# A change to a kernel

A Trainium2 kernel in raw Bass. Each change is traced through the code before it is run; then its result is given, and at the end why.

## The inputs

From the reference program:

~~~python
D_MODEL = 1024
BATCH = 1
SEQ = 1024
DEPTH = 1
N_META = 16
D_MIX = D_MODEL
LRU_WIDTH = D_MIX // 2
LRU_HEADS = 8
LRU_HEAD_DIM = LRU_WIDTH // LRU_HEADS
LRU_CONV = 4
LRU_C = 8.0
MLA_HEADS = 8
QK_NOPE = 64
QK_ROPE = 32
QK_DIM = QK_NOPE + QK_ROPE
V_DIM = (D_MIX - LRU_WIDTH) // MLA_HEADS
Q_LORA = 256
KV_LORA = 128
ROPE_THETA = 10000.0
Q_BLOCK = 128
D_FF = 2816
FFN_CONV = 3
EPS = 1e-6
NEG_INF = -1e30
IN_COLS = 2 * LRU_WIDTH + Q_LORA + KV_LORA + QK_ROPE
kernel_name = "hymba_rglru_mla_convglu_encoder"
_drawn_inputs = setup_inputs
def setup_inputs(seed: int = 0) -> dict:
    key = jax.random.key(seed)
    ks = jax.random.split(key, 32)
    f32 = jnp.float32
    def nrm(k, shape, fan_in):
        return jax.random.normal(k, shape, f32) * (fan_in ** -0.5)
    def gain(k, shape):
        return 1.0 + 0.02 * jax.random.normal(k, shape, f32)
    L = DEPTH
    a0 = jax.random.uniform(ks[10], (L, 2, LRU_WIDTH), f32, 0.9, 0.999)
    return {
        "x": jax.random.normal(ks[0], (BATCH, SEQ, D_MODEL), f32),
        "meta_tokens": jax.random.normal(ks[1], (N_META, D_MODEL), f32),
        "norm_mix_g": gain(ks[2], (L, D_MODEL)),
        "w_in": nrm(ks[3], (L, D_MODEL, IN_COLS), D_MODEL),
        "conv_lru_w": nrm(ks[4], (L, LRU_CONV, LRU_WIDTH), LRU_CONV),
        "conv_lru_b": 0.01 * jax.random.normal(ks[5], (L, LRU_WIDTH), f32),
        "lru_w_a": nrm(ks[6], (L, 2, LRU_HEADS, LRU_HEAD_DIM, LRU_HEAD_DIM), LRU_HEAD_DIM),
        "lru_b_a": 0.1 * jax.random.normal(ks[7], (L, 2, LRU_WIDTH), f32),
        "lru_w_x": nrm(ks[8], (L, 2, LRU_HEADS, LRU_HEAD_DIM, LRU_HEAD_DIM), LRU_HEAD_DIM),
        "lru_b_x": 0.1 * jax.random.normal(ks[9], (L, 2, LRU_WIDTH), f32),
        "lru_lambda": jnp.log(a0) - jnp.log1p(-a0),
        "lru_gate_g": gain(ks[11], (L, LRU_WIDTH)),
        "q_latent_g": gain(ks[12], (L, Q_LORA)),
        "w_uq": nrm(ks[13], (L, Q_LORA, MLA_HEADS * QK_DIM), Q_LORA),
        "kv_latent_g": gain(ks[14], (L, KV_LORA)),
        "w_ukv": nrm(ks[15], (L, KV_LORA, MLA_HEADS * (QK_NOPE + V_DIM)), KV_LORA),
        "q_norm_g": gain(ks[16], (L, QK_DIM)),
        "k_norm_g": gain(ks[17], (L, QK_DIM)),
        "mla_out_g": gain(ks[18], (L, MLA_HEADS * V_DIM)),
        "w_out": nrm(ks[19], (L, D_MIX, D_MODEL), D_MIX),
        "norm_ffn_g": gain(ks[20], (L, D_MODEL)),
        "w_ffn_up": nrm(ks[21], (L, D_MODEL, 2 * D_FF), D_MODEL),
        "conv_ffn_w": nrm(ks[22], (L, FFN_CONV, D_FF), FFN_CONV),
        "conv_ffn_b": 0.01 * jax.random.normal(ks[23], (L, D_FF), f32),
        "w_ffn_down": nrm(ks[24], (L, D_FF, D_MODEL), D_FF),
    }
def setup_inputs(seed=0):
    import zlib
    import numpy as np
    out = dict(_drawn_inputs(seed))
    spreads = {}
    factors = {'lru_b_a': 4.846,
     'lru_b_x': 3.138,
     'lru_gate_g': 5.191,
     'q_latent_g': 5.53,
     'kv_latent_g': 3.043,
     'q_norm_g': 5.045,
     'k_norm_g': 5.48,
     'mla_out_g': 5.512,
     'norm_ffn_g': 5.176,
     'conv_ffn_b': 8.0}
    for name, (base, spread) in spreads.items():
        noise = np.random.default_rng([zlib.crc32(name.encode()), seed]).standard_normal(out[name].shape)
        drawn = base * np.exp(spread * noise) if base else spread * noise
        out[name] = __import__('jax').numpy.asarray(drawn.astype(out[name].dtype))
    for name, factor in factors.items():
        out[name] = (out[name] * factor).astype(out[name].dtype)
    return out
~~~

## The kernel

This version passes the check below. Parts that the changes do not touch are left out, as marked.

~~~python
from contextlib import ExitStack
import numpy as np
import concourse.bass as bass
from concourse import mybir
F32 = mybir.dt.float32
F32R = mybir.dt.float32r
ACT = mybir.ActivationFunctionType
ALU = mybir.AluOpType
AX = mybir.AxisListType
P = 128
D = 1024
KD = D // P
META = 16
SEQ = 1024
T = META + SEQ
XT = SEQ // P
# ... lines 17 to 22 left out
NOPE, ROPE = 64, 32
# ... lines 24 to 27 left out
NFF = FF // P
# ... lines 29 to 53 left out
def f32(ap):
    return ap.bitcast(F32)
# ... lines 56 to 62 left out
def split_products(nc, out, w_h, w_l, x_h, x_l, first, last):
    nc.tensor.matmul(out, w_h, x_h, start=first, stop=False)
    nc.tensor.matmul(out, w_h, x_l, start=False, stop=False)
    return nc.tensor.matmul(out, w_l, x_h, start=False, stop=last)
M_SMALL = 0
M_YL = 1400
# ... lines 69 to 87 left out
M_WR = M_XN + 2 * KD * T
# ... lines 89 to 98 left out
NQ, NKV = HEADS * QK, HEADS * (NOPE + VD)
# ... lines 100 to 102 left out
def front_phase(nc, place, con, yl, qk, v, bank, dram, sem):
# ... lines 104 to 106 left out
    w_h, w_raw, w_l = ([place(f"{name}{b}", M_WR + 2048 * b + o, (KD, P), dt) for b in range(3)]
# ... lines 108 to 113 left out
    A, X, W = ([place(f"lru_{name}{d}", M_LRU + T * (3 * d + i), (T,)) for d in range(2)]
# ... lines 115 to 150 left out
        return LOAD_CH if (kind, f) in (("x", 0), ("c", 0)) else CH
# ... lines 152 to 182 left out
    LOADS = [(META, 0)] + [(P, META + P * i) for i in range(XT)]
# ... lines 184 to 188 left out
    def rows(i):
# ... lines 190 to 275 left out
        for n, ts in PARTS:
# ... lines 277 to 283 left out
        for n, ts in PARTS:
# ... lines 285 to 299 left out
    def scalar(act):
        link = chain(act, sem["act_link"])
        def high_w(n):
            cols = ROPE if tiles[n][0] == "k" else P
            act.wait_ge(sem["w_in"][n % 3], 16 * (n // 3 + 1))
            nc.scalar.activation(w_h[n % 3][:, :, 0:cols], w_raw[n % 3][:, :, 0:cols], ACT.Copy).then_inc(sem["w_hi"], 1)
        def high_gw(f):
            act.wait_ge(sem["gw_in"], 16 * (f + 1))
            nc.scalar.activation(gw_h, gw_raw, ACT.Copy).then_inc(sem["gw_hi"], 1)
        def square_x(j):
            n, _ = LOADS[j]
# ... lines 311 to 315 left out
        def std_x(j):
            n, _ = LOADS[j]
            act.wait_ge(sem["x_var"], j + 1)
            nc.scalar.activation(x_ss[0:n, j:j + 1], x_ss[0:n, j:j + 1], ACT.Sqrt).then_inc(sem["x_std"], 1)
        def high_x(j):
            n, t0 = LOADS[j]
            act.wait_ge(sem["x_t"], j + 1)
            nc.scalar.activation(xn_h[:, :, t0:t0 + n], tp(j)[:, :, 0:n], ACT.Copy).then_inc(sem["x_hi"], 1)
# ... lines 324 to 332 left out
        def read_c(k, c):
# ... lines 334 to 338 left out
            nc.scalar.activation(c_h[:, k, c0:c0 + cn], x, ACT.Copy, scale=g).then_inc(sem["c_hi"], 1)
        def high_xc(f):
# ... lines 341 to 344 left out
            nc.scalar.activation(xc_h, xc[f % 2], ACT.Copy).then_inc(sem["xc_hi"], 1)
# ... lines 346 to 438 left out
        for n, ts in PARTS:
            nc.scalar.activation(psq[0:n, ts], st_ps[0:n, ts, 16:16 + ROPE], ACT.Square).then_inc(sem["pe_sq"], 1)
        for n, ts in PARTS:
            nc.scalar.activation(kpe[0:n, ts], st_ps[0:n, ts, 16:16 + ROPE], ACT.Copy).then_inc(sem["kpe_tm"], 1)
        act.wait_ge(sem["uq_in"], 16)
        nc.scalar.activation(uq_h, uq_raw, ACT.Copy).then_inc(sem["uq_hi"], 1)
        act.wait_ge(sem["ukv_in"], 16)
        nc.scalar.activation(ukv_h, ukv_raw, ACT.Copy).then_inc(sem["ukv_hi"], 1)
# ... lines 447 to 449 left out
        for n, ts in PARTS:
            nc.scalar.activation(r_kv[0:n, ts], r_kv[0:n, ts], ACT.Sqrt).then_inc(sem["kv_std"], 1)
# ... lines 452 to 473 left out
    def vector(dve):
        link = chain(dve, sem["dve_link"])
        def low_w(n):
            cols = ROPE if tiles[n][0] == "k" else P
            dve.wait_ge(sem["w_hi"], n + 1)
            nc.vector.tensor_tensor(w_l[n % 3][:, :, 0:cols], w_raw[n % 3][:, :, 0:cols], f32(w_h[n % 3][:, :, 0:cols]),
                                    ALU.subtract).then_inc(sem["w_lo"], 1)
        def low_gw(f):
            dve.wait_ge(sem["gw_hi"], f + 1)
            nc.vector.tensor_tensor(gw_l, gw_raw, f32(gw_h), ALU.subtract).then_inc(sem["gw_lo"], 1)
        def var_x(j):
            n, _ = LOADS[j]
# ... lines 486 to 488 left out
        def scale_x(j):
            n, _ = LOADS[j]
# ... lines 491 to 523 left out
        def low_c(k, c):
            c0, cn = chunk(("c", k, c))
            g = col("q_g", k) if k < 2 else col("kv_g", 0)
            dve.wait_ge(sem["c_hi"], c_units.index(("c", k, c)) + 1)
# ... lines 528 to 543 left out
        def low_xc(f):
            dve.wait_ge(sem["xc_hi"], f + 1)
            nc.vector.tensor_tensor(xc_l, xc[f % 2], f32(xc_h), ALU.subtract).then_inc(sem["xc_lo"], 1)
# ... lines 547 to 622 left out
        for n, ts in PARTS:
            nc.vector.tensor_scalar(r_kv[0:n, ts], st_ps[0:n, ts, 2], 1.0 / KVL, EPS, ALU.mult, ALU.add)\
              .then_inc(sem["kv_var"], 1)
        for p, (n, ts) in enumerate(PARTS):
# ... lines 627 to 631 left out
        for n, ts in PARTS:
# ... lines 633 to 635 left out
        nc.vector.tensor_tensor(uq_l, uq_raw, f32(uq_h), ALU.subtract).then_inc(sem["uq_lo"], 1)
        gate_out(1)
        dve.wait_ge(sem["ukv_hi"], 1)
        nc.vector.tensor_tensor(ukv_l, ukv_raw, f32(ukv_h), ALU.subtract).then_inc(sem["ukv_lo"], 1)
# ... lines 640 to 642 left out
        for n, ts in PARTS:
            nc.vector.reciprocal(r_kv[0:n, ts], r_kv[0:n, ts]).then_inc(sem["kv_rstd"], 1)
# ... lines 645 to 659 left out
        def sum_q(i):
            st = stat[0:rows(i), i % 2]
            dve.wait_ge(sem["q_squares"], i + 1)
            nc.vector.tensor_reduce(st[:, 16:24], qsq[0:rows(i)], AX.X, ALU.add).then_inc(sem["q_summed"], 1)
        def sum_k(i):
            st = stat[0:rows(i), i % 2]
            dve.wait_ge(sem["k_squares"], i + 1)
            nc.vector.tensor_reduce(st[:, 24:32], ksq[0:rows(i)], AX.X, ALU.add).then_inc(sem["k_summed"], 1)
# ... lines 668 to 704 left out
    def tensor(pe):
        def free_bank(u):
            n = at_unit[u]
            before = last_user(bank_no[n], n)
            if before:
                wait_read(pe, before)
            elif bank_no[n] >= 4:
                pe.wait_ge(sem["x_lo"], NL)
        def transpose_x(j):
            n, _ = LOADS[j]
# ... lines 715 to 734 left out
        def gate_products(f):
            pe.wait_ge(sem["gw_lo"], f + 1)
            pe.wait_ge(sem["xc_lo"], f + 1)
            for u in units_of("G", f):
                _, _, d, w, c = u
# ... lines 740 to 766 left out
        for kind, f in order:
# ... lines 768 to 779 left out
        for i in range(NT):
# ... lines 781 to 785 left out
            for b in range(2):
                cols = slice(b * NQ // 2, (b + 1) * NQ // 2)
# ... lines 788 to 797 left out
            for b in range(2):
                cols = slice(b * NKV // 2, (b + 1) * NKV // 2)
# ... lines 800 to 803 left out
M_YM = M_2
# ... lines 805 to 807 left out
PAIRS = XT // 2
NB = 7
PC = NB * (KD // 2) * P
M_XH = M_YL
M_H = M_XH + PAIRS * PC
M_R1 = M_H + XT * D
M_XL = M_YM + (KD // 2) * (SEQ + 2) - 2 * PC
# ... lines 815 to 817 left out
BLOCKS = ("b11", "b21", "b22", "t1", "t3", "t2", "t4")
def norm_maps(place):
    x_h, x_l = (place(name, at, (PAIRS, NB, D // 2), F32R) for name, at in (("x_hi", M_XH), ("x_lo", M_XL)))
# ... lines 821 to 824 left out
def attention_out_phase(nc, place, con, qk, v, yl, ym, res_t, x_h, x_l, up_raw, s_h, s_l, halo, bank, dram, sem):
# ... lines 826 to 884 left out
    def before(j):
# ... lines 886 to 892 left out
        return sum(HIGH.get(i[0], 0) for i in jobs[:number[j]])
# ... lines 894 to 905 left out
    def rows(g):
        return P if g % SLOTS < XT else META
    G = HEADS * SLOTS
    def recip_row(eng, h):
# ... lines 910 to 912 left out
        eng.dma_start(dram["recip"].rearrange("(a b) -> a b", b=XT), rs).then_inc(sem["recip_row"], 16)
# ... lines 914 to 916 left out
        eng.dma_start(rb, dram["recip"].unsqueeze(0).broadcast_to([VD, SEQ])).then_inc(sem["recip_in"], 16)
# ... lines 918 to 966 left out
    GROUPS = [("M", 0), ("M", 1), ("A", 0), ("B", 0), ("A", 1), ("B", 1)]
# ... lines 968 to 1020 left out
    def sync(sp):
        for h in range(HEADS):
            if h == END:
                sp.wait_ge(sem["ysum"], 4)
                for k in range(4):
                    sp.dma_start(raw_of(k), dram["w_out"][P * k:P * k + P, 0:half]).then_inc(sem["wo_a"][k], 16)
# ... lines 1027 to 1036 left out
            if h == END:
                sp.wait_ge(sem["side_done"], number[("tm", END)] + 1)
                for i in range(4):
                    sp.dma_start(res_t[:, i, :], dram["x_tm"][P * i:P * i + P, :]).then_inc(sem["res_a"], 16)
            if h:
                recip_row(sp, h - 1)
        for i in range(4, XT):
            sp.dma_start(res_t[:, i, :], dram["x_tm"][P * i:P * i + P, :]).then_inc(sem["res_b"], 16)
        sp.wait_ge(sem["s_done"], SLOTS * END)
        for k in range(LF, KD):
            sp.wait_ge(sem["wo_lo"], k - LF + 1)
            sp.dma_start(raw0[k % 4], dram["w_out"][P * k:P * k + P, 0:half]).then_inc(sem["wo_a"][k % 4], 16)
        sp.wait_ge(sem["s_done"], G)
        for k in range(LF):
            sp.dma_start(raw1[k], dram["w_out"][P * k:P * k + P, half:]).then_inc(sem["wo_in"][k], 16)
# ... lines 1052 to 1054 left out
        for k in range(LF, KD):
            sp.dma_start(raw1[k], dram["w_out"][P * k:P * k + P, half:]).then_inc(sem["wo_a"][k - LF], 16)
        sp.dma_start(hm, dram["meta_tm"][META - 2:META, :]).then_inc(sem["res_in"], 16)
        sp.dma_start(fg, dram["ffn_g"]).then_inc(sem["res_in"], 16)
        sp.wait_ge(sem["wo_lo"], 2 * KD)
        sp.dma_start(up_raw[:, 0, :], dram["w_up"][0, 0]).then_inc(sem["up_in"][0], 16)
        sp.wait_ge(sem["wo_mm"], upto("M", XT))
        for b in range(1, 4):
            sp.dma_start(up_raw[:, b, :], dram["w_up"][0, b]).then_inc(sem["up_in"][b], 16)
    def gpsimd(pool):
# ... lines 1065 to 1077 left out
        for kind, j in ORDER:
            pieces = y_pieces(kind, j)
            for m, (y, high, low_part) in enumerate(pieces):
                pool.wait_ge(sem["y_hi"], y_count(kind, j) - len(pieces) + m + 1)
                nc.gpsimd.tensor_tensor(low_part, y, f32(high), ALU.subtract).then_inc(sem["y_lo"], 1)
    def square_h(act, t):
# ... lines 1084 to 1088 left out
        elif t >= 2:
            p = t // 2 - 1
            act.wait_ge(sem["hn_t"], NB * p + (5 if t % 2 else 2))
# ... lines 1092 to 1097 left out
    def high_h(act, n):
# ... lines 1099 to 1104 left out
        nc.scalar.activation(piece(x_h, n), block_ps(n), ACT.Copy).then_inc(sem["hn_hi"], 1)
    def scalar(act):
        def job(j):
# ... lines 1108 to 1128 left out
            elif kind == "r":
                if h:
                    act.wait_ge(sem["row_in"], 16 * h)
                nc.scalar.activation(r_row, side[0:XT, 0:P], ACT.Copy, scale=-1.0).then_inc(sem["side_read_act"], 1)
# ... lines 1133 to 1147 left out
        def split_y(kind, j):
            if j >= 2:
                act.wait_ge(sem["wo_mm"], j - 1 if kind == "L" else upto("B", j - 2))
            for y, high, _ in y_pieces(kind, j):
                nc.scalar.activation(high, y, ACT.Copy).then_inc(sem["y_hi"], 1)
        def split_w(m):
# ... lines 1154 to 1159 left out
            nc.scalar.activation(wo(m // KD, k)[0], raw_of(m), ACT.Copy, scale=g).then_inc(sem["wo_hi"], 1)
# ... lines 1161 to 1193 left out
        for h, s in steps:
# ... lines 1195 to 1197 left out
            if h >= 1 and s == 2:
# ... lines 1199 to 1201 left out
                nc.scalar.activation(o_sb[0:VD + 2], o_ps[0:VD + 2], ACT.Copy).then_inc(sem["o_read"], 1)
# ... lines 1203 to 1265 left out
    def vector(dve):
# ... lines 1267 to 1366 left out
        for h, s in steps:
# ... lines 1368 to 1371 left out
            def low_half(c):
# ... lines 1373 to 1378 left out
                nc.vector.tensor_tensor(e_l[(g - 1) % 2][:, cs], e_f[(g - 1) % 3][:, cs],
                                        f32(e_h[(g - 1) % 3][:, cs]), ALU.subtract).then_inc(sem["e_lo"], 1)
# ... lines 1381 to 1449 left out
        def token_sums(p):
            a, b = hn
            dve.wait_ge(sem["hn"], 2 * p + 2)
            if p:
                dve.wait_ge(sem["hn_t"], NB * p)
            nc.vector.tensor_tensor(tb[0], b[:, 0:half], a[:, 0:half], ALU.subtract).then_inc(sem["tok_sum"], 1)
            dve.wait_ge(sem["tok_sum"], 4 * p + 1)
            nc.vector.tensor_tensor(b[:, 0:half], b[:, half:], b[:, 0:half], ALU.subtract).then_inc(sem["tok_sum"], 1)
            nc.vector.tensor_tensor(tb[1], b[:, half:], tb[0], ALU.subtract).then_inc(sem["tok_sum"], 1)
            dve.wait_ge(sem["tok_sum"], 4 * p + 3)
            nc.vector.tensor_tensor(tb[2], a[:, half:], tb[1], ALU.subtract).then_inc(sem["tok_sum"], 1)
# ... lines 1461 to 1471 left out
        for t in range(XT):
# ... lines 1473 to 1489 left out
            if t == 1:
                dve.wait_ge(sem["up_hi"], 1)
                nc.vector.tensor_tensor(s_l[0], up_raw[:, 0].rearrange("p (k n) -> p k n", k=4), f32(s_h[0]),
                                        ALU.subtract).then_inc(sem["up_lo"], 1)
# ... lines 1494 to 1664 left out
        for q, (kind, t) in enumerate(GROUPS):
# ... lines 1666 to 1692 left out
def ffn_phase(nc, place, con, hn_m, wo_all, h, x_h, x_l, up_raw, s_h, s_l, halo, bank, dram, out, sem):
    HALF_D = D // 2
    at = M_R2 + 3072
    for b in (1, 2):
        s_h.append(place(f"slot_h{b}", at, (4, P), F32R)); at += 512
        s_l.append(place(f"slot_l{b}", at, (4, P), F32R))
# ... lines 1699 to 1701 left out
    s_h.append(place("slot_h3", M_R1 + 1032, (4, P), F32R))
    s_l.append(place("slot_l3", at, (4, P), F32R)); at += 512
    base = at
    av = [place(f"act{e}", base + 2 * D + 4 * D * e, (SEQ,)) for e in range(2)]
    b_raw = [place(f"dn_raw{e}", base + D * e, (D,)) for e in range(2)]
    a_slots = [[place(f"a_{n}{b}", base + 3 * D + HALF_D * (2 * b + m), (HALF_D,), F32R) for m, n in enumerate("hl")]
               for b in range(2)]
    b_slots = [[place(f"dn_{n}{b}", base + (5 * D, 7 * D)[b] + HALF_D * m, (HALF_D,), F32R) for m, n in enumerate("hl")]
# ... lines 1710 to 1716 stand in the diff
    up_first = av
    first_sums = {name: place(f"first_{name}", at, (4, P)) for name, at in
                  (("s3", M_R2 + 3072 + 2560 + D), ("s2", M_R2 + 3072 + 2560 + D + 512),
                   ("s4", M_R2 + 3072 + 2560 + 3 * D + 2 * SEQ), ("s1", M_R2 + 3072 + 2560))}
# ... lines 1721 to 1723 left out
    GROUPS = NFF // 2
# ... lines 1725 to 1727 left out
    PRODUCTS = [(0, "b11", 0, True), (1, "t1", 2, True), (2, "t2", 0, False), (3, "b21", 3, True), (0, "t3", 0, False),
# ... lines 1729 to 1731 left out
    P1, P5, P6, P2, P7, P3, P4 = range(1, 8)
# ... lines 1733 to 1736 left out
    A_ORDER = ("11", "22", "12", "21")
# ... lines 1738 to 1746 left out
    def part(x, q, o=0):
        m, c = PLACES[q]
        return x[m][:, o + HALF * c:o + HALF * c + HALF]
    def target(g, a, q):
        return part(up_first, q) if a and isinstance(g, int) and g == 0 else part(gs, q, 2)
    def products(g, a, n):
        return 14 * g + 7 * a + n
# ... lines 1754 to 1758 left out
        return 7 * g + 4 * a + n
    def dve_reads(g, a, n):
        return 6 * g + 3 * a + n
# ... lines 1762 to 1769 stand in the diff
        return 14 * g + 2 * k + 1 + b
    def down_done(g, k, i=3):
        return ND * g + 4 * k + i + 1
    def down_added(g, k, i=3):
        return 4 + 8 * g + ADDED_BY_DVE[k] + i + 1
# ... lines 1775 to 1781 stand in the diff
        return b_raw[e][:, HALF_D * c:HALF_D * c + HALF_D]
    def b_of(k):
        return (b_block(0, 0), b_block(0, 0), b_block(0, 1), b_block(0, 0), b_block(1, 0), b_block(0, 1), b_block(1, 1))[k]
# ... lines 1785 to 1787 left out
    def over_groups(eng, first, steady, last):
        first(0)
        with eng.Fori(1, GROUPS - 1) as g:
            steady(g)
        last(GROUPS - 1)
    def sync(sp):
# ... lines 1794 to 1809 left out
        def load_down(g):
            ready(sp, "dn_lo", 14 * g)
            for e in range(2):
# ... lines 1813 to 1831 stand in the diff
        def first_low(slot, x, count):
            pool.wait_ge(sem["up_hi"], count)
            nc.gpsimd.tensor_tensor(s_l[slot], x, f32(s_h[slot]), ALU.subtract).then_inc(sem["up_lo"], 1)
# ... lines 1835 to 1839 left out
        pool.wait_ge(sem["tok_sum"], 4 * PAIRS)
        first_low(1, first_sums["s1"], N_S1)
        pool.wait_ge(sem["up_sum"], 1)
        first_sum(first_sums["s2"], first_sums["s1"], raw[A11], ALU.subtract)
        first_low(3, raw[A12], N_A12)
# ... lines 1845 to 1863 stand in the diff
        nc.scalar.activation(s_h[3], raw[A12], ACT.Copy).then_inc(sem["up_hi"], 1)
    def scalar(act):
        def col(name, i):
            return par[:, bass.ds(COLS[name] + i, 1)]
        def high(slot, x):
            nc.scalar.activation(s_h[slot], x, ACT.Copy).then_inc(sem["up_hi"], 1)
        def raw_in(b, g, a):
            act.wait_ge(sem["up_in"][b], 32 * g + 16 * a + 16)
        def high_a11(g, a):
            ready(act, "pr_mm", products(g, a, P7 - 7))
# ... lines 1874 to 1890 left out
        def high_a22(g, a):
            ready(act, "pr_mm", products(g, a, P6))
            raw_in(A22, g, a)
            high(2, raw[A22])
        def high_s4(g, a):
            ready(act, "pr_mm", products(g, a, P2))
            ready(act, "up_sum", sums(g, a, SUM_S4))
            high(3, sum_of("s4", g, a))
        def read(g, a, n, j, q):
            ready(act, "pr_mm", products(g, a, n))
# ... lines 1901 to 1921 stand in the diff
        def stage(g, k, p):
            b = STAGE_OF[k]
# ... lines 1924 to 1930 stand in the diff
        def tap(g, m):
            ready(act, "acc_dve", dve_reads(g, 0, E12))
            if m == 0:
                ready(act, "prod", 4 * g)
                act.wait_ge(sem["halo_mm"], g + 1)
                for e in range(2):
                    nc.scalar.activation(gs[e][:, 1:2], bank(1)[:, 2 * e:2 * e + 1], ACT.Copy).then_inc(sem["halo_in"], 1)
                act.wait_ge(sem["halo_in"], 2 * g + 3)
            else:
                act.wait_ge(sem["acc_act"], act_reads(g, 0, R21))
            nc.scalar.activation(cv[m], gs[m][:, 1:1 + SEQ], ACT.Identity, scale=col("ffn_w", 6 * g + 3 * m),
                                 bias=col("ffn_b", 2 * g + m)).then_inc(sem["conv_a"], 1)
        def silu(g, m):
# ... lines 1944 to 1951 stand in the diff
            if d is not None:
                high_a(d, 1)
            read(g, 0, P5, 1, "22")
            if d is not None:
                stage(d, 0, 0)
                stage(d, 0, 1)
                high_b(d, 1)
                high_down(d, 2)
            high_a22(g, 0)
            read(g, 0, P6, 2, "12")
            high_s4(g, 0)
            if d is not None:
                high_down(d, 3)
            high_a11(g, 1)
            high_s1(g, 1)
            high_a12(g, 1)
            if d is not None:
                stage(d, 2, 0)
# ... lines 1970 to 1987 stand in the diff
            read(g, 1, P5, 1, "22")
            if d is None:
                silu(g, 0)
                silu(g, 1)
            high_a22(g, 1)
            read(g, 1, P6, 2, "12")
            if d is not None:
                stage(d, 4, 0)
                stage(d, 4, 1)
                high_down(d, 6)
            high_s4(g, 1)
            if more:
                high_a11(g + 1, 0)
            if d is not None:
                stage(d, 5, 0)
                stage(d, 5, 1)
# ... lines 2004 to 2020 stand in the diff
          .then_inc(sem["halo_in"], 1)
# ... lines 2022 to 2035 stand in the diff
        for m in range(2):
            ins = nc.vector.memset(gs[m][:, SEQ + 2:SEQ + 4], 0.0)
        ins.then_inc(sem["dn_read"], 4)
        dve.wait_ge(sem["dn_read"], 4)
        def col(name, i):
            return par[:, bass.ds(COLS[name] + i, 1)]
        def low(slot, x, count):
            dve.wait_ge(sem["up_hi"], count)
            nc.vector.tensor_tensor(s_l[slot], x, f32(s_h[slot]), ALU.subtract).then_inc(sem["up_lo"], 1)
# ... lines 2045 to 2051 left out
        def sum_s3(g, a):
# ... lines 2053 to 2055 left out
            nc.vector.tensor_tensor(raw[A21], raw[A11], raw[A21], ALU.subtract).then_inc(sem["up_sum"], 1)
        def sum_s2(g, a):
            dve.wait_ge(sem["up_sum"], sums(g, a, SUM_S3))
            dve.wait_ge(sem["up_lo"], splits(g, a, N_A11))
            nc.vector.tensor_tensor(raw[A11], s1, raw[A11], ALU.subtract).then_inc(sem["up_sum"], 1)
# ... lines 2061 to 2065 left out
        def sum_s4(g, a):
# ... lines 2067 to 2069 left out
            nc.vector.tensor_tensor(raw[A12], raw[A12], raw[A11], ALU.subtract).then_inc(sem["up_sum"], 1)
        def low_s2(g, a):
            low(2, sum_of("s2", g, a), splits(g, a, N_S2))
# ... lines 2073 to 2096 left out
        def evacuate(g, a, n, j, q):
            ready(dve, "pr_mm", products(g, a, n))
            ready(dve, "acc_act", act_reads(g, a, {"11": R1, "22": R5, "12": R2}[q]))
            nc.vector.tensor_tensor(target(g, a, q), acc(j, a), target(g, a, q), ALU.add).then_inc(sem["acc_dve"], 1)
        def product(g, n):
            q = A_ORDER[n]
            if n < 3:
                dve.wait_ge(sem["silu"], 2 * g + 1 + PLACES[q][0])
                dve.wait_ge(sem["acc_dve"], dve_reads(g, 1, n + 1))
                nc.vector.tensor_tensor(part(av, q), target(g, 1, q), part(cv, q), ALU.mult).then_inc(sem["prod"], 1)
            else:
                ready(dve, "pr_mm", products(g, 1, P4))
# ... lines 2109 to 2118 stand in the diff
        def down_sum(o, x, y, op):
            nc.vector.tensor_tensor(o, x, y, op).then_inc(sem["dn_sum"], 1)
        def sum_a3(g):
            dve.wait_ge(sem["prod"], 4 * g + 3)
            down_sum(part(av, "12"), part(av, "11"), part(av, "12"), ALU.subtract)
        def sum_b3(g):
            for e in range(2):
                dve.wait_ge(sem["dn_in"][e], 16 * g + 16)
            down_sum(b_block(0, 1), b_block(1, 1), b_block(0, 1), ALU.subtract)
        def sum_a2(g):
            dve.wait_ge(sem["dn_sum"], down_sums(g, SUM_A3))
            down_sum(s2_a, part(av, "22"), part(av, "12"), ALU.subtract)
        def sum_a1(g):
            dve.wait_ge(sem["dn_sum"], down_sums(g, SUM_A2))
            dve.wait_ge(sem["dn_lo"], down_splits(g, 0, 0))
            down_sum(part(av, "11"), s2_a, part(av, "11"), ALU.add)
        def sum_b2(g):
            dve.wait_ge(sem["dn_sum"], down_sums(g, SUM_B3))
            dve.wait_ge(sem["dn_lo"], down_splits(g, 0))
            down_sum(b_block(0, 0), b_block(0, 1), b_block(0, 0), ALU.add)
        def sum_a4(g):
            dve.wait_ge(sem["prod"], 4 * g + 4)
            dve.wait_ge(sem["dn_sum"], down_sums(g, SUM_A1))
            dve.wait_ge(sem["dn_lo"], down_splits(g, 1, 0))
            down_sum(s2_a, part(av, "21"), s2_a, ALU.subtract)
        def sum_b1(g):
            dve.wait_ge(sem["dn_sum"], down_sums(g, SUM_B2))
            dve.wait_ge(sem["dn_lo"], down_splits(g, 2))
            down_sum(b_block(0, 1), b_block(1, 1), b_block(0, 0), ALU.subtract)
        def sum_b4(g):
            dve.wait_ge(sem["dn_sum"], down_sums(g, SUM_B1))
            dve.wait_ge(sem["dn_lo"], down_splits(g, 1))
            down_sum(b_block(0, 0), b_block(1, 0), b_block(0, 0), ALU.subtract)
# ... lines 2152 to 2158 left out
        def add_down(g, k):
            for i in range(4):
                r = h[:, i, HALF_D:D]
                if i == 0:
                    dve.wait_ge(sem["dn_read"], down_added(g, k, -1))
                dve.wait_ge(sem["dn_mm"], down_done(g, k, i))
                nc.vector.tensor_tensor(r, bank(4 + i), r, ALU.add).then_inc(sem["dn_read"], 1)
# ... lines 2166 to 2170 left out
        def unit_0(g, d=None):
# ... lines 2172 to 2182 left out
            evacuate(g, 0, P2, 3, "11")
            low_s4(g, 0)
            if d is not None:
                add_down(d, 1)
                low_down(d, 3)
            evacuate(g, 0, P7, 4, "22")
            low_a11(g, 1)
            next_sums(g, 1)
            evacuate(g, 0, P3, 5, "12")
            low_a12(g, 1)
# ... lines 2193 to 2201 stand in the diff
            low_s3(g, 1)
            if d is not None:
                low_down(d, 5)
            if more:
                halo_part(g + 1, 0)
            low_a22(g, 1)
            if d is not None:
                low_down(d, 6)
            evacuate(g, 1, P2, 3, "11")
            product(g, 0)
            low_s4(g, 1)
            evacuate(g, 1, P7, 4, "22")
            product(g, 1)
# ... lines 2215 to 2247 stand in the diff
        dve.wait_ge(sem["up_lo"], N_S2)
        dve.wait_ge(sem["up_sum"], SUM_S4)
        def first(g):
            unit_0(g)
            unit_1(g)
        def group(g):
            unit_0(g, g - 1)
            unit_1(g, g - 1)
# ... lines 2256 to 2262 stand in the diff
            if a == 0:
                ready(pe, "acc_act", act_reads(g - 1, 0, R21))
            else:
                ready(pe, "prod", 4 * g)
# ... lines 2267 to 2279 left out
    def unit_product(pe, g, a, j):
        slot, name, _, fresh = PRODUCTS[j]
# ... lines 2282 to 2292 left out
    def tensor_first(pe):
        pe.wait_ge(sem["hn_lo"], 3 * NB + 1)
        pe.wait_ge(sem["h_done"], wo_all - 2)
        unit_product(pe, 0, 0, 0).then_inc(sem["pr_mm"], 1)
    def tensor(pe):
# ... lines 2298 to 2303 left out
        def unit(g, a, d=None):
            for j in range(len(PRODUCTS)):
                unit_product(pe, g, a, j).then_inc(sem["pr_mm"], 1)
                if a == 0 and j == 3:
                    halo_product(g)
                if d is not None and (7 * a + j) % 2:
                    down(d, (7 * a + j) // 2)
        def first_unit():
            pe.wait_ge(sem["hn_lo"], 3 * NB + 4)
            pe.wait_ge(sem["h_done"], wo_all)
            unit_product(pe, 0, 0, 1).then_inc(sem["pr_mm"], 1)
            pe.wait_ge(sem["hn"], NT)
            for k in range(KD):
                ins = nc.tensor.transpose(bank(1)[:, 2 * k:2 * k + 2], hn_m[0:2, P * k:P * k + P], con["ident"][0:2, 0:2])
            ins.then_inc(sem["halo_t"], 1)
            pe.wait_ge(sem["hn_lo"], 4 * NB)
            for j in range(2, len(PRODUCTS)):
# ... lines 2321 to 2329 stand in the diff
                else:
                    pe.wait_ge(sem["dn_read"], down_added(g, 1, i) if k else down_added(g, 1, i) - 4)
                ts = slice(P * i, P * i + P)
                terms = ((a_h, w_h), (a_h, w_l), (a_l, w_h))
                for n, (x, w) in enumerate(terms):
                    ins = nc.tensor.matmul(bank(4 + i), x[:, ts], w, start=k in FRESH and n == 0, stop=n == 2,
                                           skip_group_check=k not in FRESH)
                ins.then_inc(sem["dn_mm"], 1)
        def first(g):
            first_unit()
            unit(g, 1)
        def group(g):
            unit(g, 0, g - 1)
# ... lines 2343 to 2350 stand in the diff
SEMS = """par_in ident_in x_meta_in mix_g_in gw_in con_in uq_in ukv_in ones pads x_sq x_var x_std xn x_t x_hi x_lo w_hi w_lo
gw_hi gw_lo lam_e lam_done unit_done read_act read_dve c_hi conv xc_hi xc_lo x_gate w_tanh a_exp scanned lru_sum
y_lru act_link dve_link tables kpe_tm pe_sq kpe_rope uq_hi uq_lo ukv_hi ukv_lo kv_var kv_std kv_rstd q_mm kv_mm q_squares
# ... lines 2354 to 2356 left out
hn_t hn_hi hn_lo up_hi up_lo dn_hi dn_lo conv_a conv2 silu prod dn_sum
dn_act dn_mm dn_read stored tok_sum halo_t halo_in halo_sum halo_mm up_sum pr_mm acc_act acc_dve conv_b""".split()
def build(nc, dram, out):
    with ExitStack() as ctx:
        place = Place(nc)
        con = constants(place)
        sem = {n: ctx.enter_context(nc.semaphore(n)) for n in SEMS}
        sem["xt_in"] = [ctx.enter_context(nc.semaphore(f"xt_in{b}")) for b in range(4)]
# ... lines 2365 to 2371 stand in the diff
        def bank(b, n=1):
            return all_banks[:, 512 * b:512 * (b + n)]
        yl = place("y_lru", M_YL, (LF, T))
        qk = place("qk", M_QK, (NT, 2 * HEADS * QK))
        v = place("v", M_V, (NT, HEADS * VW), F32R)
        front = front_phase(nc, place, con, yl, qk, v, bank, dram, sem)
        ym = place("y_mla", M_YM, (KD // 2, SEQ + 2))
        h = place("h", M_H, (XT, D))
        x_h, x_l, up_raw, s_h, s_l = norm_maps(place)
        halo = place("halo", con["late"], (KD,))
        attention = attention_out_phase(nc, place, con, qk, v, yl, ym, h, x_h, x_l, up_raw, s_h, s_l, halo, bank, dram, sem)
        ffn = ffn_phase(nc, place, con, attention["hn_meta"], attention["groups"], h, x_h, x_l, up_raw, s_h, s_l, halo, bank, dram, out, sem)
        with nc.Block() as block:
            @block.sync
            def _(sp):
# ... lines 2387 to 2390 left out
            def _(pool):
# ... lines 2392 to 2395 left out
            def _(act):
# ... lines 2397 to 2402 left out
            def _(dve):
# ... lines 2404 to 2407 left out
            def _(pe):
# ... lines 2409 to 2413 left out
def _pack(inputs):
    a = {k: np.ascontiguousarray(np.asarray(v)) for k, v in inputs.items()}
    def cols(v):
# ... lines 2417 to 2452 left out
    return {
# ... lines 2454 to 2459 left out
        "ffn_g": np.ascontiguousarray(np.broadcast_to(a["norm_ffn_g"][0][None], (P, D))),
        "w_up": np.ascontiguousarray(up), "w_down": a["w_ffn_down"][0],
    }
def kernel(**inputs):
    import concourse.bacc as _bacc
    from concourse.bass_utils import run_bass_kernel_spmd as _run
    nc = _bacc.Bacc("TRN2", target_bir_lowering=False, num_devices=1, dynamic_dma_scratch_size=1024)
    arrays, dram = {}, {}
    for name, a in _pack(inputs).items():
# ... lines 2469 to 2474 stand in the diff
    return r.results[0]["out_0"].reshape(1, SEQ, D)
~~~

## The check

Each version is built for the chip and then run in the instruction-level simulator with its race detector on. The run must end, and the outputs must be finite and agree with the reference within bounds. A version can fail by a data race, a semaphore race, a deadlock, NaN or inf, wrong values, a read of memory that it has not written, or a refusal by the build. The simulator fills memory that was never written with NaN and refuses most reads of bytes that still belong to an earlier tile.

## Change 1, to the kernel above

~~~diff
--- before.py
+++ after.py
@@ -1710,7 +1710,15 @@
                for b in range(2)]
     at += 8 * D
     s2_a = place("act_sum", con["late"] + 8 + 2 * P, (HALF_D,))
-    staged = [place("sum_22", M_H + 4 * D, (4, HALF_D)), place("sum_21", M_H + 6 * D, (4, HALF_D)), h[:, 0:4, 0:HALF_D]]
+    for x, n, i in ((a_slots, "a", 0), (b_slots, "dn", 2)):
+        x.append([place(f"{n}_{m}2", M_H + D * (i + j), (HALF_D,), F32R) for j, m in enumerate("hl")])
+    staged = [place(f"staged{b}", M_H + 2 * D * (2 + b), (4, HALF_D)) for b in range(2)]
+    b11, t1, t2, b21 = (BLOCKS.index(n) for n in ("b11", "t1", "t2", "b21"))
+    over_h, over_l = (place(n, o, (PAIRS, NB, HALF_D)) for n, o in (("last_sums_h", M_XH), ("last_sums_l", M_XL)))
+    last_sum = {"21": over_h[:, :, b11], "11": over_l[:, :, b11], "22": over_h[:, :, t1], "12": h[:, 0:4, HALF_D:D]}
+    last_b = [x[:, :, t2] for x in (x_h, x_l)]
+    last_a = [x[:, :, b21] for x in (x_h, x_l)]
+    summed = {q: dram["down_sums"][n] for n, q in enumerate(("11", "21", "22"))}
     gs = [place("gate0", M_R1, (SEQ + 4,)), place("gate1", at, (SEQ + 4,))]; at += SEQ + 8
     cv = [place(f"gate_conv{e}", at + SEQ * e, (SEQ,)) for e in range(2)]; at += 2 * SEQ
     assert at <= WORDS and M_R1 + 1544 <= M_XL, at
@@ -1762,8 +1770,13 @@
     SUM_A3, SUM_B3, SUM_A2, SUM_A1, SUM_B2, SUM_A4, SUM_B1, SUM_B4 = range(1, 9)
     ADDED_BY_DVE = {1: 0, 6: 4}
     STAGED = {0: 0, 2: 1, 3: 2, 4: 3, 5: 4}
-    STAGE_OF = {0: 2, 2: 0, 3: 1, 4: 2, 5: 0}
+    STAGE_OF = {0: 0, 2: 1, 3: 0, 4: 1, 5: 0}
+    USE_OF = {0: 0, 2: 0, 3: 1, 4: 1, 5: 2}
+    QUARTER = {0: "11", 2: "22", 3: "21", 4: "11", 5: "22"}
+    SLOT = (0, 1, 2, 0, 1, 2, 1)
     FRESH = (0, 4, 5)
+    LAST = GROUPS - 1
+    LAST_TILES = [(q, i) for q in ("21", "11", "12", "22") for i in range(4)]
     def down_sums(g, n):
         return 8 * g + n
     def down_splits(g, k, b=1):
@@ -1775,7 +1788,10 @@
     def down_staged(g, k, p=1):
         return 10 * g + 2 * STAGED[k] + p + 1
     def stage_uses(g, k):
-        return g if k == 3 else 2 * g + (k in (4, 5))
+        b = STAGE_OF[k]
+        return (3, 2)[b] * g + USE_OF[k]
+    def last_read(n):
+        return down_added(LAST - 1, 6) + n + 1
     def a_of(k):
         return (part(av, "11"), s2_a, part(av, "12"), part(av, "22"), part(av, "21"), part(av, "11"), s2_a)[k]
     def b_block(e, c):
@@ -1813,19 +1829,29 @@
                 sp.dma_start(b_raw[e], dram["w_down"].rearrange("(t p) n -> t p n", p=P)[bass.ds(2 * g + e, 1)]
                              .rearrange("o p n -> p (o n)")).then_inc(sem["dn_in"][e], 16)
         sp.wait_ge(sem["hn"], NT)
-        for i in range(XT):
-            cols = slice(0, HALF_D if i < 4 else D)
-            sp.dma_start(out[P * i:P * i + P, cols], h[:, i, cols]).then_inc(sem["stored"], 16)
+        for q, (i, c) in (("11", (0, 0)), ("21", (4, 0)), ("22", (4, HALF_D))):
+            sp.dma_start(summed[q].rearrange("p (i n) -> p i n", i=4), h[:, i:i + 4, c:c + HALF_D])\
+              .then_inc(sem["stored"], 16)
         load_unit(0, 1)
         with sp.Fori(1, GROUPS) as g:
             load_unit(g, 0)
             load_down(g - 1)
             load_unit(g, 1)
         load_down(GROUPS - 1)
-        for i in range(4):
-            sp.wait_ge(sem["dn_read"], down_added(GROUPS - 1, 6, i))
-            sp.dma_start(out[P * i:P * i + P, HALF_D:D], h[:, i, HALF_D:D]).then_inc(sem["stored"], 16)
-        sp.wait_ge(sem["stored"], 16 * (XT + 4))
+        def load_sum(n, q, k, last_use):
+            sp.wait_ge(sem["pr_mm"], products(LAST, 1, last_use))
+            sp.wait_ge(sem["added"][STAGE_OF[k]], 16 * (stage_uses(LAST - 1, k) + 1))
+            sp.wait_ge(sem["stored"], 16 * (3 + n))
+            sp.dma_start(last_sum[q], summed[q].rearrange("p (i n) -> p i n", i=4)).then_inc(sem["stored"], 16)
+        load_sum(0, "21", 3, P1)
+        load_sum(1, "11", 4, P1)
+        load_sum(2, "22", 5, P5)
+        sp.wait_ge(sem["stored"], 16 * 6)
+        for n, (q, i) in enumerate(LAST_TILES):
+            r, c = P * (i + (4 if q[0] == "2" else 0)), HALF_D if q[1] == "2" else 0
+            sp.wait_ge(sem["dn_read"], last_read(n))
+            sp.dma_start(out[r:r + P, c:c + HALF_D], last_sum[q][:, i]).then_inc(sem["stored"], 16)
+        sp.wait_ge(sem["stored"], 16 * (6 + 4 * 4))
     def gpsimd(pool):
         def first_sum(out, x, y, op):
             nc.gpsimd.tensor_tensor(out, x, y, op).then_inc(sem["up_sum"], 1)
@@ -1845,19 +1871,18 @@
         first_low(2, first_sums["s2"], N_S2)
         first_sum(first_sums["s3"], raw[A11], raw[A21], ALU.subtract)
         first_sum(first_sums["s4"], raw[A12], first_sums["s2"], ALU.subtract)
-        def add_out(g, k):
-            rows, c = {0: (0, 0), 2: (4, 1), 3: (4, 0), 4: (0, 0), 5: (4, 1)}[k]
+        def add_staged(g, k):
             b = STAGE_OF[k]
-            for p in range(2):
-                r = P * (rows + 2 * p)
-                pool.wait_ge(sem["dn_act"], down_staged(g, k, p))
-                nc.gpsimd.dma_start(out[r:r + 2 * P, HALF_D * c:HALF_D * c + HALF_D].rearrange("(i p) n -> p i n", p=P),
-                                    staged[b][:, 2 * p:2 * p + 2, :], accum_op=ALU.add).then_inc(sem["added"][b], 16)
-        for g in range(GROUPS):
+            before = {0: 4, 4: 0, 2: 5, 5: 2}.get(k)
+            if before is not None and (g or before < k):
+                uses = stage_uses(g if before < k else g - 1, before) + 1
+                pool.wait_ge(sem["added"][STAGE_OF[before]], 16 * uses)
+            pool.wait_ge(sem["dn_act"], down_staged(g, k))
+            nc.gpsimd.dma_start(summed[QUARTER[k]], staged[b].rearrange("p i n -> p (i n)"), accum_op=ALU.add)\
+              .then_inc(sem["added"][b], 16)
+        for g in range(LAST):
             for k in STAGED:
-                add_out(g, k)
-        for b in range(3):
-            pool.wait_ge(sem["added"][b], 32 * GROUPS * (1 if b == 1 else 2))
+                add_staged(g, k)
     def scalar_first(act):
         act.wait_ge(sem["up_sum"], SUM_S1)
         nc.scalar.activation(s_h[1], first_sums["s1"], ACT.Copy).then_inc(sem["up_hi"], 1)
@@ -1901,21 +1926,22 @@
             nc.scalar.activation(target(g, a, q), acc(j, a), ACT.Copy).then_inc(sem["acc_act"], 1)
         def high_a(g, k):
             if k == 0:
+                act.wait_ge(sem["prod"], 4 * g + 1)
+            if k == 1:
                 ready(act, "dn_mm", down_done(g - 1, 6))
-                act.wait_ge(sem["prod"], 4 * g + 1)
-            if k >= 2:
-                act.wait_ge(sem["dn_mm"], down_done(g, k - 2))
+            if k >= 3:
+                act.wait_ge(sem["dn_mm"], down_done(g, {3: 0, 4: 1, 5: 2, 6: 4}[k]))
             if k in (3, 4):
                 act.wait_ge(sem["prod"], 4 * g + {3: 2, 4: 4}[k])
             if k in (1, 2, 5, 6):
                 act.wait_ge(sem["dn_sum"], down_sums(g, {1: SUM_A2, 2: SUM_A3, 5: SUM_A1, 6: SUM_A4}[k]))
-            nc.scalar.activation(a_slots[k % 2][0], a_of(k), ACT.Copy).then_inc(sem["dn_hi"], 1)
+            nc.scalar.activation(a_slots[SLOT[k]][0], a_of(k), ACT.Copy).then_inc(sem["dn_hi"], 1)
         def high_b(g, k):
             if k in (0, 4, 6):
                 act.wait_ge(sem["dn_in"][0 if k == 0 else 1], 16 * g + 16)
             else:
                 act.wait_ge(sem["dn_sum"], down_sums(g, {1: SUM_B2, 2: SUM_B3, 3: SUM_B4, 5: SUM_B1}[k]))
-            nc.scalar.activation(b_slots[k % 2][0], b_of(k), ACT.Copy).then_inc(sem["dn_hi"], 1)
+            nc.scalar.activation(b_slots[SLOT[k]][0], b_of(k), ACT.Copy).then_inc(sem["dn_hi"], 1)
         def high_down(g, k):
             high_a(g, k)
             high_b(g, k)
@@ -1924,7 +1950,7 @@
             if p == 0:
                 uses = stage_uses(g, k)
                 if not isinstance(uses, int) or uses > 0:
-                    act.wait_ge(sem["added"][b], 32 * uses)
+                    act.wait_ge(sem["added"][b], 16 * uses)
             act.wait_ge(sem["dn_mm"], down_done(g, k, 2 * p + 1))
             nc.scalar.activation(staged[b][:, 2 * p:2 * p + 2, :], bank(4 + 2 * p, 2).rearrange("p (i n) -> p i n", i=2),
                                  ACT.Copy).then_inc(sem["dn_act"], 1)
@@ -1944,8 +1970,6 @@
             act.wait_ge(sem["conv2"], 2 * g + m + 1)
             nc.scalar.activation(cv[m], cv[m], ACT.Silu).then_inc(sem["silu"], 1)
         def unit_0(g, d=None):
-            if d is not None:
-                high_down(d, 0)
             high_s3(g, 0)
             ready(act, "prod", 4 * g)
             read(g, 0, P1, 0, "11")
@@ -1970,18 +1994,18 @@
                 stage(d, 2, 1)
             tap(g, 0)
             read(g, 0, P4, 6, "21")
+            tap(g, 1)
             high_s2(g, 1)
-            tap(g, 1)
             if d is not None:
                 high_down(d, 4)
                 silu(g, 0)
         def unit_1(g, d=None, more=True):
             high_s3(g, 1)
             if d is not None:
-                silu(g, 1)
                 act.wait_ge(sem["conv2"], 2 * g + 2)
             read(g, 1, P1, 0, "11")
             if d is not None:
+                silu(g, 1)
                 high_down(d, 5)
                 stage(d, 3, 0)
                 stage(d, 3, 1)
@@ -2004,17 +2028,17 @@
             if more:
                 high_s1(g + 1, 0)
                 high_a12(g + 1, 0)
+                high_down(g, 0)
                 high_s2(g + 1, 0)
-        def down_alone(g):
-            high_down(g, 0)
-            high_down(g, 1)
-            for k in range(7):
-                if k in STAGED:
-                    stage(g, k, 0)
-                if k < 5:
-                    high_down(g, k + 2)
-                if k in STAGED:
-                    stage(g, k, 1)
+        def last_high_b(e):
+            act.wait_ge(sem["dn_in"][e], 16 * LAST + 16)
+            act.wait_ge(sem["pr_mm"], products(LAST, 1, P6))
+            nc.scalar.activation(last_b[0][:, 2 * e:2 * e + 2], b_raw[e].rearrange("p (c n) -> p c n", c=2), ACT.Copy)\
+              .then_inc(sem["dn_hi"], 1)
+        def last_high_a(n):
+            act.wait_ge(sem["pr_mm"], products(LAST, 1, P2))
+            act.wait_ge(sem["prod"], 4 * LAST + n + 1)
+            nc.scalar.activation(last_a[0][:, n], part(av, A_ORDER[n]), ACT.Copy).then_inc(sem["dn_hi"], 1)
         high_s2(0, 0)
         act.wait_ge(sem["halo_t"], 1)
         nc.scalar.activation(halo, bank(1)[:, 0:2 * KD].rearrange("p (k n) -> p k n", n=2)[:, :, 1], ACT.Copy)\
@@ -2022,14 +2046,17 @@
         def first(g):
             unit_0(g)
             unit_1(g)
-            act.wait_ge(sem["stored"], 16 * XT)
+            act.wait_ge(sem["stored"], 16 * 3)
         def group(g):
             unit_0(g, g - 1)
             unit_1(g, g - 1)
         def last(g):
             unit_0(g, g - 1)
             unit_1(g, g - 1, False)
-            down_alone(g)
+            for e in range(2):
+                last_high_b(e)
+            for n in range(4):
+                last_high_a(n)
         over_groups(act, first, group, last)
     def vector(dve):
         dve.wait_ge(sem["hn"], NT)
@@ -2109,10 +2136,10 @@
                 nc.vector.tensor_tensor(part(av, q), acc(6, 1), part(cv, q), ALU.mult).then_inc(sem["prod"], 1)
         def low_a(g, k):
             dve.wait_ge(sem["dn_hi"], down_splits(g, k, 0))
-            nc.vector.tensor_tensor(a_slots[k % 2][1], a_of(k), f32(a_slots[k % 2][0]), ALU.subtract).then_inc(sem["dn_lo"], 1)
+            nc.vector.tensor_tensor(a_slots[SLOT[k]][1], a_of(k), f32(a_slots[SLOT[k]][0]), ALU.subtract).then_inc(sem["dn_lo"], 1)
         def low_b(g, k):
             dve.wait_ge(sem["dn_hi"], down_splits(g, k))
-            nc.vector.tensor_tensor(b_slots[k % 2][1], b_of(k), f32(b_slots[k % 2][0]), ALU.subtract).then_inc(sem["dn_lo"], 1)
+            nc.vector.tensor_tensor(b_slots[SLOT[k]][1], b_of(k), f32(b_slots[SLOT[k]][0]), ALU.subtract).then_inc(sem["dn_lo"], 1)
         def low_down(g, k):
             low_a(g, k)
             low_b(g, k)
@@ -2193,9 +2220,9 @@
             sum_s4(g, 1)
             taps(g, 0, 1)
             taps(g, 0, 2)
-            low_s2(g, 1)
             taps(g, 1, 1)
             taps(g, 1, 2)
+            low_s2(g, 1)
             if d is not None:
                 low_down(d, 4)
         def unit_1(g, d=None, more=True):
@@ -2215,33 +2242,47 @@
             if more:
                 low_a11(g + 1, 0)
                 next_sums(g + 1, 0)
+            else:
+                last_low_b(0)
+                last_low_a(0)
+                last_low_b(1)
+                last_low_a(1)
             evacuate(g, 1, P3, 5, "12")
             product(g, 2)
             if more:
                 low_a12(g + 1, 0)
+                low_down(g, 0)
+            else:
+                last_low_a(2)
             product(g, 3)
-            sum_a3(g)
-            sum_b3(g)
-            sum_a2(g)
+            if more:
+                sum_a3(g)
+                sum_b3(g)
+                sum_a2(g)
             if d is not None:
                 add_down(d, 6)
-            low_down(g, 0)
             if more:
                 low_s2(g + 1, 0)
                 halo_part(g + 1, 1)
                 sum_s4(g + 1, 0)
-        def down_alone(g):
-            sum_a1(g)
-            sum_b2(g)
-            low_down(g, 1)
-            sum_a4(g)
-            low_down(g, 2)
-            sum_b1(g)
-            sum_b4(g)
-            add_down(g, 1)
-            for k in range(3, 7):
-                low_down(g, k)
-            add_down(g, 6)
+        def last_low_b(e):
+            dve.wait_ge(sem["dn_hi"], down_splits(LAST - 1, 6) + e + 1)
+            nc.vector.tensor_tensor(last_b[1][:, 2 * e:2 * e + 2], b_raw[e].rearrange("p (c n) -> p c n", c=2),
+                                    f32(last_b[0][:, 2 * e:2 * e + 2]), ALU.subtract).then_inc(sem["dn_lo"], 1)
+        def last_low_a(n):
+            dve.wait_ge(sem["dn_hi"], down_splits(LAST - 1, 6) + n + 3)
+            nc.vector.tensor_tensor(last_a[1][:, n], part(av, A_ORDER[n]), f32(last_a[0][:, n]), ALU.subtract)\
+              .then_inc(sem["dn_lo"], 1)
+        def last_add(n):
+            q, i = LAST_TILES[n]
+            r = last_sum[q][:, i]
+            if i == 0:
+                if q == "12":
+                    dve.wait_ge(sem["dn_read"], down_added(LAST - 1, 6))
+                else:
+                    dve.wait_ge(sem["stored"], 16 * (4 + ("21", "11", "22").index(q)))
+            dve.wait_ge(sem["dn_mm"], down_done(LAST - 1, 6) + n + 1)
+            nc.vector.tensor_tensor(r, bank(4 + n % 4), r, ALU.add).then_inc(sem["dn_read"], 1)
         dve.wait_ge(sem["halo_in"], 1)
         halo_part(0, 0)
         halo_part(0, 1)
@@ -2256,7 +2297,9 @@
         def last(g):
             unit_0(g, g - 1)
             unit_1(g, g - 1, False)
-            down_alone(g)
+            last_low_a(3)
+            for n in range(len(LAST_TILES)):
+                last_add(n)
         over_groups(dve, first, group, last)
     def bank_free(pe, g, a, j):
         if j == 0:
@@ -2321,9 +2364,21 @@
                 unit_product(pe, 0, 0, j).then_inc(sem["pr_mm"], 1)
                 if j == 4:
                     halo_product(0)
+        def last_product(n):
+            q, i = LAST_TILES[n]
+            t, c = q[0] == "2", q[1] == "2"
+            if i == 0:
+                pe.wait_ge(sem["dn_lo"], down_splits(LAST - 1, 6) + (5 if n == 0 else 6))
+            pe.wait_ge(sem["dn_read"], last_read(n - 4))
+            for e in range(2):
+                a = A_ORDER.index({(0, 0): "11", (1, 1): "22", (0, 1): "12", (1, 0): "21"}[e, int(t)])
+                ts = slice(P * i, P * i + P)
+                ins = split_products(nc, bank(4 + n % 4), last_a[0][:, a, ts], last_a[1][:, a, ts],
+                                     last_b[0][:, 2 * e + c], last_b[1][:, 2 * e + c], e == 0, e == 1)
+            ins.then_inc(sem["dn_mm"], 1)
         def down(g, k):
             pe.wait_ge(sem["dn_lo"], down_splits(g, k))
-            (a_h, a_l), (w_h, w_l) = a_slots[k % 2], b_slots[k % 2]
+            (a_h, a_l), (w_h, w_l) = a_slots[SLOT[k]], b_slots[SLOT[k]]
             for i in range(4):
                 if k - 1 in STAGED:
                     pe.wait_ge(sem["dn_act"], down_staged(g, k - 1, i // 2))
@@ -2343,8 +2398,8 @@
             unit(g, 1, g - 1)
         def last(g):
             group(g)
-            for k in range(7):
-                down(g, k)
+            for n in range(len(LAST_TILES)):
+                last_product(n)
         over_groups(pe, first, group, last)
     return {"sync": sync, "gpsimd": gpsimd, "scalar": scalar, "vector": vector, "tensor": tensor,
             "scalar_first": scalar_first, "tensor_first": tensor_first}
@@ -2365,7 +2420,7 @@
         sem["wo_a"] = [ctx.enter_context(nc.semaphore(f"wo_a{b}")) for b in range(4)]
         sem["wo_in"] = [ctx.enter_context(nc.semaphore(f"wo_in{b}")) for b in range(4)]
         sem["up_in"] = [ctx.enter_context(nc.semaphore(f"up_in{b}")) for b in range(4)]
-        sem["added"] = [ctx.enter_context(nc.semaphore(f"added{b}")) for b in range(3)]
+        sem["added"] = [ctx.enter_context(nc.semaphore(f"added{b}")) for b in range(2)]
         sem["dn_in"] = [ctx.enter_context(nc.semaphore(f"dn_in{b}")) for b in range(2)]
         sem["w_in"] = [ctx.enter_context(nc.semaphore(f"w_in{b}")) for b in range(3)]
         all_banks = ctx.enter_context(nc.psum_tensor("banks", [P, 8 * 512], F32))
@@ -2469,6 +2524,7 @@
         arrays[f"in_{name}"] = a
         dram[name] = nc.dram_tensor(f"in_{name}", a.shape, mybir.dt.from_np(a.dtype), kind="ExternalInput").ap()
     dram["recip"] = nc.dram_tensor("recip", (SEQ,), F32, kind="Internal").ap()
+    dram["down_sums"] = nc.dram_tensor("down_sums", (3, P, 4 * (D // 2)), F32, kind="Internal").ap()
     out = nc.dram_tensor("out_0", (SEQ, D), F32, kind="ExternalOutput").ap()
     build(nc, dram, out)
     r = _run(nc, [arrays], core_ids=[0])
~~~

### Trace

1. Hunks in order.
- Slot 2 joins `a_slots`/`b_slots`, placed in `h`; `staged` becomes two buffers; `last_sum` (all but its "12", which is in `h`), `last_b`, `last_a` alias blocks of `x_h`/`x_l`; `summed` is new DRAM.
- Tables: `STAGE_OF`, `USE_OF`, `QUARTER`, `SLOT`, `LAST_TILES`, `stage_uses`, `last_read`.
- Sync: three stores to `summed`, three `load_sum`, sixteen output stores.
- Pool: `add_staged` makes one accumulating DMA per staged product, for `range(LAST)`.
- Scalar: waits in `high_a`, the slot table, stage waits of 16, earlier `high_down(g, 0)`, moved `tap` and `silu`, new `last_high_a/b`.
- Vector: moved `low_s2` and `low_down(g, 0)`, new last lows and adds.
- Tensor: `last_product` replaces the seven last `down`.
- Two `added` semaphores; DRAM tensor `down_sums`.

2. Slot 2 and staging memory. The slots sit at `M_H + D*(0..3)`, 512 words each, so in the left halves of rows 0 to 3. `staged` covers `M_H+4D` to `M_H+8D`, all of rows 4 to 7. The right halves of rows 0 to 3, still summed by `add_down`, are untouched. Are the old residuals saved first? The three stores cover exactly "11", "21" and "22", and scalar executes `act.wait_ge(sem["stored"], 16 * 3)` before group 1, where `high_a(0, 2)` and `stage(0, 0, ..)` first write. Vector's low parts follow through `dn_hi`. The count 48 is the full sum of all DMAs issued so far, so it means that all three ended.

3. Slot reuse, `SLOT = (0,1,2,0,1,2,1)`.
- k=3 waits for product 0, k=4 for 1, k=5 for 2, k=6 for 4: each is the previous user.
- k=1 follows k=6 of the previous group, by `ready(act, "dn_mm", down_done(g - 1, 6))`. That wait also covers k=2 after the previous k=5.
- k=0 has no `dn_mm` wait left. May it overwrite slot 0 while `down(g-1, 3)` reads it? It is issued at the end of `unit_1(g)`, after `high_down(g-1, 6)`, which waited for `down_done(g-1, 4)`. The Trainium skill's tensor engine page states that matmuls complete in program order, so product 3 is over.
- In group 0, b slot 0 lies on the first `s4` (base+5D). `prod` 1 comes from vector after its `low_s4(0, 0)`, and `high_a(0, 0)` waits for it.

4. Does the early `high_down(g, 0)` deadlock? Scalar needs `prod` 4g+1 and `dn_in[0]` 16g+16. Vector's `product(g, 0)` precedes `low_down(g, 0)`. `load_down(g)` follows `load_unit(g+1, 0)` on sync and needs `dn_lo` 14g, reached by vector's `low_down(g-1, 6)` earlier in `unit_1`. The bodies of `load_unit` are left out, but scalar's `high_a12(g+1, 0)` and vector's `low_a12(g+1, 0)` already sit before this point, and the last reads of the old A22 and s4 sums are earlier on both queues. Counts stay in order: 14(g-1)+14, then 14g+1 and 14g+2. No cycle shows. `sum_a3` and `sum_b3` change "12" and block (0,1), neither of which is read for k=0.

5. The moved taps. Scalar now runs `tap(g, 0)`, `read P4`, `tap(g, 1)`, `high_s2(g, 1)`; vector runs all taps, then `low_s2`. No other high or low part moves across s2, so `up_hi` and `up_lo` numbering stays. `tap(g, 1)` needs only `acc_act` R21, just given by the read. `silu(g, 1)` comes after `read(g, 1, P1)`; the `conv2` wait of 2g+2 still stands before that read, and vector's products wait on `silu` later. These close.

6. Staging counts. Buffer 0 is used by k=0,3,5 (3g, 3g+1, 3g+2), buffer 1 by k=2,4 (2g, 2g+1). For d=1: k=0 waits 16·3, k=3 waits 16·4, k=5 waits 16·5. A buffer is refilled only once its previous DMA has given its full 16, so two DMAs never share one `added` semaphore in flight. Partial counts cannot meet a wait.

7. Do two accumulates meet in one DRAM quarter? "11" takes k=0 and 4: pool before k=4 waits `added[0]` 16(3g+1); before k=0 of g it waits `added[1]` 16·2g. "22" takes k=2 and 5: k=5 waits `added[1]` 16(2g+1), k=2 waits `added[0]` 16·3g. "21" takes only k=3; its previous DMA is proven over by `stage(g-1, 5)`, and pool follows scalar through `dn_act`. The Trainium skill's DMA page requires exactly this wait between accumulates. The DMA is issued from Pool, as accumulation needs. Pool's order 0,2,3,4,5 equals scalar's stage order, and each `before` was issued earlier, so no hang.

8. Last-group memory. Blocks: b11 is read by P1 (j=0), t1 by P5 (j=1), t2 by P6 (j=2), b21 by P2 (j=3). `load_sum` waits P1, P1, P5; `last_high_b` waits P6; `last_high_a` waits P2. "21" lies in high b11, "11" in low b11, "22" in high t1: disjoint. Each block appears as [128,4,512], which fits `[:, 2*e:2*e+2]` against `b_raw[e]` as (2,512). High and low parts are written as F32R before the matmul.

9. Last-group counts. `down_splits(LAST-1, 6)` is 14·LAST. Scalar adds b0 (+1), b1 (+2), a0 to a3 (+3 to +6); vector waits +1, +3, +2, +4, +5, +6 and issues b0, a0, b1, a1, a2, a3. PE's first quarter "21" uses a "12" (index 2) and "22" (index 1) with both b: `dn_lo` +5 covers them. The rest wait +6.

10. Can the last lows hang vector, which blocks before `evacuate P3`? They need scalar past `stage(d, 5)`, so `down(d, 5)` after PE's j=4, whose operands and `low_down(d, 5)` are earlier. `last_high_a(0)` and `(1)` need `prod` +1 and +2, both issued before. `last_low_a(2)` follows `product(2)`, `last_low_a(3)` follows `product(3)`. No cycle.

11. Is the algebra right? `sum_a3` makes "11"−"12" and `sum_a2` makes "22"−S3, Winograd's S3=A11−A21 and S2; so stored "12" is token half 1, FF tile 0. The map `(0, 1): "12"`, `(1, 0): "21"` agrees. For output "21", e=0 takes "12" with column block 0, e=1 takes "22" with block 2. `QUARTER` equals the old rows and columns of `add_out`; "12" stays with vector in `h`.

12. Banks and stores. `last_read(n-4)` for n=0 is 8·LAST+1, the first `dn_read` of `add_down(LAST-1, 6)`; n=4 waits 8·LAST+5, the first `last_add`. `dn_mm` is 28·LAST+n+1. One start per tile (e=0, first term) and one stop. `stored`: loads are issued at 48, 64, 80, each after the former ended; vector waits 64, 80, 96 for "21", "11", "22". Outputs wait `last_read(n)`; the end is 16·22 for 3+3+16 DMAs. The final k=3, k=4 and k=5 counts, with step 7's chains, cover each quarter's accumulates before its load.

13. Legality: the accumulating DMA moves 2048 fp32 per partition, which equals the CCE element maximum of the DMA page and does not exceed it. Growth lies inside existing regions; `at` does not change.

14. No fault was found. The riskiest new access is the high part of k=0 into slot 0 without a wait of its own; `high_a(g-1, 6)`'s wait on product 4, with in-order matmuls, closes it. The left-out `load_unit` waits are the remaining doubt. The forecast is a pass.

Verdict before the run: it passes the check (chance of passing: 87 in 100).

### Result

The version passed the check. It also gave the right result on a Trainium2 chip.

## Why change 1 passed

A near version failed with a semaphore race:

~~~text
SemaphoreRace: DVE (I-4883) waits for semaphore $220 stored >= 64, which can be met by SP (I-556) (incremented it to 64) and also by SP (I-562) (incremented it to 96): on hardware the wait may pass after either.
~~~

From that version to this one:

~~~diff
--- before.py
+++ after.py
@@ -1839,11 +1839,13 @@
             load_unit(g, 1)
         load_down(GROUPS - 1)
-        def load_sum(q, k, n):
-            sp.wait_ge(sem["pr_mm"], products(LAST, 1, n))
+        def load_sum(n, q, k, last_use):
+            sp.wait_ge(sem["pr_mm"], products(LAST, 1, last_use))
             sp.wait_ge(sem["added"][STAGE_OF[k]], 16 * (stage_uses(LAST - 1, k) + 1))
+            sp.wait_ge(sem["stored"], 16 * (3 + n))
             sp.dma_start(last_sum[q], summed[q].rearrange("p (i n) -> p i n", i=4)).then_inc(sem["stored"], 16)
-        load_sum("21", 3, P1)
-        load_sum("11", 4, P1)
-        load_sum("22", 5, P5)
+        load_sum(0, "21", 3, P1)
+        load_sum(1, "11", 4, P1)
+        load_sum(2, "22", 5, P5)
+        sp.wait_ge(sem["stored"], 16 * 6)
         for n, (q, i) in enumerate(LAST_TILES):
             r, c = P * (i + (4 if q[0] == "2" else 0)), HALF_D if q[1] == "2" else 0
~~~

The easiest place to break is `stored`, which counts three saves, three reloads and sixteen output stores. Vector's `last_add` waits for 64, 80 and 96 before it reads "21", "11" and "22".

The near version issued the three reloads without waiting for one another. From 48, whichever finished first, or increments of several together, could make 64. The message says so: the wait `stored >= 64` can be met by SP I-556 or by I-562. These are likely the "21" and "22" reloads; the message names neither. A wait met by the wrong reload would let vector add to a block whose data had not landed.

Now `sp.wait_ge(sem["stored"], 16 * (3 + n))` stands before each reload: they are issued at 48, 64 and 80, each after the former's full 16, so each value has one source. `sp.wait_ge(sem["stored"], 16 * 6)` keeps output stores out of the count until 96.

The rule, only one set of increments that can meet each waited value, comes from the message. The Trainium skill's DMA page gives the hardware ground: DMAs in flight that share a semaphore can fill each other's count.

This version ran right on a chip; the near one has no chip run (not run).

The trace in hindsight. The forecast was right. Step 12 decided it: "loads are issued at 48, 64, 80, each after the former ended". It passed over the `16 * 6` wait that keeps output stores from making up 96, so that half was left unclosed; step 14 ranked a slot reuse as riskiest instead.

Step 5 is false: "`tap(g, 1)` needs only `acc_act` R21". `tap` also opens with `ready(act, "acc_dve", dve_reads(g, 0, E12))` for both m; `tap(g, 0)` has already passed it, so nothing follows.

Step 4 rested on `load_unit`, which is left out; the pass settles that doubt for the simulator, and the chip run gave the right result.

To carry over. When several DMAs increment one semaphore and a consumer waits for separate values to tell them apart, check that each is issued only after the former's full count, and that later DMAs on that semaphore are held until the last waited value is reached.
